# A change to a kernel

A Trainium2 kernel in Tile. Each change is traced through the code before it is run; then its result is given, and at the end why.

## The inputs

From the reference program:

~~~python
D_MODEL = 1024
BATCH = 1
SEQ = 256
DEPTH = 1
EPS = 1e-6
POOL_WINDOWS = (2, 4, 8, 16)
N_POOL_GROUPS = len(POOL_WINDOWS)
POOL_WIDTH = D_MODEL // 2
POOL_GC = POOL_WIDTH // N_POOL_GROUPS
HEAD_DIM = 64
N_Q_HEADS = (D_MODEL // 2) // HEAD_DIM
N_KV_HEADS = 2
GROUP = N_Q_HEADS // N_KV_HEADS
ATTN_WIDTH = N_Q_HEADS * HEAD_DIM
KV_WIDTH = N_KV_HEADS * HEAD_DIM
WINDOW = 128
BLOCK = 128
NEG_INF = -1e30
ROPE_THETA = 500000.0
ROT_DIM = HEAD_DIM // 4
N_BRANCHES = 2
GATE_WIDTH = N_BRANCHES * D_MODEL
IN_SPLITS = (POOL_WIDTH, POOL_WIDTH + ATTN_WIDTH, POOL_WIDTH + ATTN_WIDTH + KV_WIDTH,
             POOL_WIDTH + ATTN_WIDTH + 2 * KV_WIDTH)
IN_WIDTH = POOL_WIDTH + ATTN_WIDTH + 2 * KV_WIDTH + GATE_WIDTH
D_FF = 4 * D_MODEL
DEPTH_2 = 2
GRID_W = 64
CTX_LEN = 256
N_MIXERS = 3
FFN_HIDDEN = -(-8 * D_MODEL // (3 * 256)) * 256
CONV_WIDTH = 3
MLA_HEADS = D_MODEL // 64
MLA_Q_LORA = 3 * D_MODEL // 4
MLA_KV_LORA = D_MODEL // 4
MLA_NOPE = 64
MLA_ROPE = 32
def setup_inputs(seed=0):
    out = dict(first_inputs(seed))
    for name, value in second_inputs(seed + 1).items():
        if name != "x":
            out[name + "_2"] = value
    return out
def setup_inputs(seed=0):
    import zlib
    import numpy as np
    out = dict(_drawn_inputs(seed))
    spreads = {}
    factors = {'b_in': 3.151,
     'attn_sinks': 4.764,
     'ctx_2': 24.871,
     'norm_mix_g_2': 6.808,
     'norm_ffn_g_2': 64.0,
     'conv_b_2': 64.0,
     'mla_q_norm_g_2': 64.0,
     'mla_w_q_up_2': 10.459,
     'mla_kv_norm_g_2': 64.0,
     'mla_qn_nope_g_2': 64.0,
     'mla_qn_rope_g_2': 64.0,
     'mla_kn_nope_g_2': 64.0,
     'mla_kn_rope_g_2': 64.0,
     'c_ctx_2': 3.572,
     'mla_w_in_2': 2.849,
     'mla_w_kv_up_2': 2.822,
     'mla_w_out_2': 2.831}
    for name, (base, spread) in spreads.items():
        noise = np.random.default_rng([zlib.crc32(name.encode()), seed]).standard_normal(out[name].shape)
        drawn = base * np.exp(spread * noise) if base else spread * noise
        out[name] = jnp.asarray(drawn.astype(out[name].dtype))
    for name, factor in factors.items():
        out[name] = (out[name] * factor).astype(out[name].dtype)
    return out
~~~

## The kernel

This version passes the check below. Parts that the changes do not touch are left out, as marked.

~~~python
import math
from contextlib import ExitStack
import numpy as np
import concourse.bass as bass
import concourse.tile as tile
from concourse import mybir
from concourse._compat import with_exitstack
from concourse.masks import make_identity
F32 = mybir.dt.float32
F32R = mybir.dt.float32r
BF16 = mybir.dt.bfloat16
AF = mybir.ActivationFunctionType
ALU = mybir.AluOpType
AX = mybir.AxisListType
D = 1024
KC = 8
T = 256
EPS = 1e-6
FF = 2816
FC = FF // 128
NEG = -1e30
def _groups(total, step):
    return [(i, min(step, total - i)) for i in range(0, total, step)]
class Weight:
    def __init__(self, name, w, cw, nk):
        K, M = w.shape
        kcs = _groups(K // 128, nk)
        self.name, self.cw, self.nk = name, cw, K // 128
        self.tiles = []
# ... lines 30 to 41 left out
    def __init__(self):
        self.cols, self.n, self.at = [], 0, {}
    def add(self, name, a):
        a = a.reshape(128, -1)
        self.at[name] = (self.n, a.shape[1])
        self.cols.append(a)
        self.n += a.shape[1]
    def vec(self, name, v):
        self.add(name, v.reshape(-1, 128).T)
    def row(self, name, v):
        v = v.reshape(1, -1)
        self.add(name, np.broadcast_to(v, (128, v.shape[1])))
    def array(self):
        return np.ascontiguousarray(np.concatenate(self.cols, axis=1))
def _interleave(a, b, n):
    K = a.shape[0]
    return np.stack([a.reshape(K, -1, n), b.reshape(K, -1, n)], axis=2).reshape(K, -1)
def _layout(inp):
    f32 = np.float32
    W = {}
    def weight(name, w, cw=256, nk=4):
        W[name] = Weight(name, w, cw, nk)
# ... lines 64 to 116 left out
    col = np.tile(np.arange(64, dtype=f32), 4)
# ... lines 118 to 127 left out
    def tok(a):
        return np.ascontiguousarray(a[0].T.reshape(KC, 128, T).transpose(1, 0, 2).reshape(128, KC * T))
# ... lines 130 to 134 left out
def body(ctx: ExitStack, tc, W, pack, pack1, small_d, small1_d, mod_d, cs_d, x_d, ctx_d, out_d):
    nc = tc.nc
    PSUM = bass.MemoryType.PSUM
    const = ctx.enter_context(tc.tile_pool(name="const", bufs=1))
    wp = ctx.enter_context(tc.tile_pool(name="wp", bufs=4))
    xp = ctx.enter_context(tc.tile_pool(name="xp", bufs=9))
    sp = ctx.enter_context(tc.tile_pool(name="sp", bufs=2))
    tiny = ctx.enter_context(tc.tile_pool(name="tiny", bufs=3))
    mm = ctx.enter_context(tc.tile_pool(name="mm", bufs=6, space=PSUM))
    ms = ctx.enter_context(tc.tile_pool(name="ms", bufs=2, space=PSUM))
    nm = [0]
    pin = tc.keep_in_program_order
    def name(s):
        nm[0] += 1
        return f"{s}_{nm[0]}"
    def bank():
        return mm.tile([128, 512], F32, tag="mm", name=name("mm"))
    def misc():
        return ms.tile([128, 512], F32, tag="ms", name=name("ms"))
    def scratch(n=512, tag="s", bufs=3):
        return sp.tile([128, n], F32, tag=tag, name=name(tag), bufs=bufs)
    def small(n, tag="t"):
        return tiny.tile([128, n], F32, tag=tag, name=name(tag))
    warm = const.tile([128, 1], F32, name="warm")
    nc.vector.memset(warm, 0.0)
    nc.scalar.copy(warm, warm)
    sm = const.tile([128, pack.n], F32, name="sm")
    h = const.tile([128, KC, 2 * T], F32, name="h")
    xv = x_d.rearrange("p (c t) -> p c t", c=KC)
    g1 = pack.at["g_mix_pre"][0] + KC
    nc.scalar.dma_start(out=sm[:, 0:g1], in_=small_d[:, 0:g1])
    for i in range(4):
        nc.sync.dma_start(out=h[:, 2 * i : 2 * i + 2, 0:T], in_=xv[:, 2 * i : 2 * i + 2, :])
    b1p = tc.tile_pool(name="b1p", bufs=1)
    modp = tc.tile_pool(name="modp", bufs=1)
    mp = modp.__enter__()
    b1 = b1p.__enter__()
    sm1 = b1.tile([128, pack1.n], F32, name="sm1")
    def cst(n, i=None, cnt=1):
        t, p = (sm, pack) if n in pack.at else (sm1, pack1)
        o, k = p.at[n]
        return t[:, o : o + k] if i is None else t[:, o + i : o + i + cnt]
    ident = const.tile([128, 128], F32, name="ident")
    make_identity(nc, ident)
    ident32 = const.tile([128, 128], F32, name="ident32")
    nc.vector.tensor_scalar(out=ident32, in0=ident, scalar1=32.0, scalar2=None, op0=ALU.mult)
    ones = const.tile([128, 128], F32, name="ones")
    nc.vector.memset(ones, 1.0)
    onesr = const.tile([128, 128], F32R, name="onesr")
    nc.vector.tensor_copy(onesr, ones)
    mhalf = const.tile([128, 16], F32, name="mhalf")
    nc.vector.memset(mhalf, -0.5)
    def split(hi, lo, src):
        nc.scalar.copy(hi, src)
        nc.vector.tensor_tensor(out=lo, in0=src, in1=hi.bitcast(F32), op=ALU.subtract)
    def load(w, g, i=None):
        out = []
        for off, n, cols in W[w].tiles[g] if i is None else [W[w].tiles[g][i]]:
            sz = n * cols
            raw = wp.tile([128, sz], F32, tag="wr", name=name("wr"), bufs=3)
            nc.sync.dma_start(out=raw, in_=W[w].ap[off : off + 128 * sz].rearrange("(p c) -> p c", p=128))
            hi = wp.tile([128, sz], F32R, tag="wh", name=name("wh"))
            lo = wp.tile([128, sz], F32R, tag="wl", name=name("wl"))
            split(hi, lo, raw)
            hv, lv = (t.rearrange("p (k c) -> p k c", k=n) for t in (hi, lo))
            out += [(hv[:, k, :], lv[:, k, :]) for k in range(n)]
        return out
    def acc(o, pairs, start, stop):
        for i, (a, b) in enumerate(pairs):
            nc.tensor.matmul(o, a, b, start=start and i == 0, stop=stop and i == len(pairs) - 1, skip_group_check=True)
    def feat(ks, X, outs, seen=None):
        seen = set() if seen is None else seen
        for k in range(len(ks)):
            feat_k(ks, k, X, outs, seen)
    def feat_k(ks, k, X, outs, seen):
        (wh, wl), (xh, xl) = ks[k], X[k]
        for m, (o, b) in enumerate(outs):
            c = slice(m * 128, (m + 1) * 128)
            acc(o, ((wh[:, c], xh), (wh[:, c], xl), (wl[:, c], xh)), b not in seen, k == len(ks) - 1)
            seen.add(b)
    def toks(ks, X, outs):
        seen = set()
        for k, (wh, wl) in enumerate(ks):
            xh, xl = X[k]
            for o, b, t0 in outs:
                s = slice(t0, t0 + 128)
                acc(o, ((xh[:, s], wh), (xl[:, s], wh), (xh[:, s], wl)), b not in seen, k == len(ks) - 1)
                seen.add(b)
    def feat2(w, g, X):
        b = bank()
        feat(load(w, g), X, [(b[:, 0:T], 0), (b[:, T : 2 * T], 0)])
        return b
    def chunks(pool, tag, n):
        res = []
        for i in range((n + 1) // 2):
            t = pool.tile([128, 2, 2 * T], F32R, tag=tag, name=name(tag))
            res += [(t[:, 0, j * T : (j + 1) * T], t[:, 1, j * T : (j + 1) * T]) for j in range(2)]
        return res[:n]
    class Stats:
        def __init__(self, n=KC // 2):
            self.bank, self.n, self.i = misc(), n, 0
        def add(self, p):
            sq = scratch()
            nc.scalar.activation(sq.rearrange("p (c t) -> p c t", c=2), p, AF.Square)
            last = self.i == self.n - 1
            if last:
                parts = [(ones, sq)]
            else:
                hi = sp.tile([128, 512], F32R, tag="sqh", name=name("sqh"))
                lo = sp.tile([128, 512], F32R, tag="sql", name=name("sql"))
                split(hi, lo, sq)
                parts = [(onesr, hi), (onesr, lo)]
            for j in range(2):
                acc(self.bank[:, 0:T], [(o, x[:, j * T : (j + 1) * T]) for o, x in parts],
                    self.i == 0 and j == 0, last and j == 1)
            self.i += 1
        def done(self):
            var, r = small(2, "var"), small(2, "r")
            for t in range(2):
                nc.vector.scalar_tensor_tensor(out=scratch(T, "y")[:, 0:128], in0=self.bank[:, t * 128 : (t + 1) * 128],
                                               scalar=EPS * D, in1=ident, op0=ALU.add, op1=ALU.mult,
                                               accum_out=var[:, t : t + 1])
            nc.gpsimd.tensor_tensor(out=r, in0=var, in1=mhalf[:, 0:2], op=ALU.pow)
            rb = misc()
            for t in range(2):
                nc.tensor.matmul(rb[:, t * 128 : (t + 1) * 128], r[:, t : t + 1].to_broadcast([128, 128]), ident32,
                                 start=t == 0, stop=True, skip_group_check=True)
            return rb[:, 0:T], r
    def pair(s, i):
        return h[:, 2 * i : 2 * i + 2, s * T : (s + 1) * T]
    def norm(s, st, dst, gain, shift):
        rb, _ = st.done()
        for c in range(KC):
            y = scratch(T, "y")
            nc.vector.scalar_tensor_tensor(out=y, in0=h[:, c, s * T : (s + 1) * T], scalar=gain(c), in1=rb,
                                           op0=ALU.mult, op1=ALU.mult)
            hi, lo = dst[c]
            nc.scalar.activation(hi, y, AF.Identity, bias=shift(c))
            nc.vector.scalar_tensor_tensor(out=lo, in0=y, scalar=shift(c), in1=hi.bitcast(F32),
                                           op0=ALU.add, op1=ALU.subtract)
    def post(src, st, gain, then):
        rb, _ = st.done()
        for c in range(KC):
            y = scratch(T, "y")
            nc.vector.scalar_tensor_tensor(out=y, in0=src[:, c, :], scalar=gain(c), in1=rb, op0=ALU.mult, op1=ALU.mult)
            (nc.gpsimd if c % 2 else nc.vector).tensor_tensor(out=lat(c), in0=lat(c), in1=y, op=ALU.add)
            then(c)
    def gained(X, c, gain):
        hi, lo = X[c]
        nc.scalar.activation(hi, lat(c), AF.Copy, scale=gain(c))
        nc.vector.scalar_tensor_tensor(out=lo, in0=lat(c), scalar=gain(c), in1=hi.bitcast(F32),
                                       op0=ALU.mult, op1=ALU.subtract)
    def lat(c):
        return h[:, c, 0:T]
    def con(c):
        return h[:, c, T : 2 * T]
    def full(pool, tag, n):
        res = []
        for i in range(n):
            t = pool.tile([128, 2, 2 * T], F32R, tag=tag, name=name(tag))
            res.append((t[:, 0, :], t[:, 1, :]))
        return res
    def half(X, s):
        return [(a[:, s * T : (s + 1) * T], b[:, s * T : (s + 1) * T]) for a, b in X]
    def wide(w, g, X):
        b = [bank(), bank()]
        feat(load(w, g), X, [(b[0], 0), (b[1], 1)])
        return b
    def by_stream(w, gs, X, order):
        ks = [load(w, g) for g in gs]
        bs = [[bank(), bank()] for g in gs]
        seen = [set() for g in gs]
        for s in order:
            xs = half(X, s)
            if s == order[0]:
                for k in range(len(xs)):
                    for i in range(len(gs)):
                        feat_k(ks[i], k, xs, [(b[:, s * T : (s + 1) * T], m) for m, b in enumerate(bs[i])], seen[i])
            else:
                for i in range(len(gs)):
                    feat(ks[i], xs, [(b[:, s * T : (s + 1) * T], m) for m, b in enumerate(bs[i])], seen[i])
            yield s, bs
    def residual(b, c, l, g, s):
        v = (lat, con)[s](c)
        nc.vector.scalar_tensor_tensor(out=v, in0=b, scalar=mod(l, s, g)(c), in1=v, op0=ALU.mult, op1=ALU.add)
    mods = [[const.tile([128, 48], F32, name=f"mod{l}{s}") for s in range(2)] for l in range(2)]
    cs = mp.tile([128, 2 * D], F32, name="cs")
    def mod_steps(l, g, streams):
        for c in range(KC):
            raw = mp.tile([128, D], F32, tag="mr", name=name("mr"), bufs=2)
            o = (8 * g + c) * 128
            nc.sync.dma_start(out=raw, in_=mod_d[l][o : o + 128, :])
            for s in streams:
                junk = mp.tile([128, D], BF16, tag="mj", name=name("mj"))
# ... lines 329 to 340 left out
    def background():
        for s in (1, 0):
            for g in range(2):
                yield from mod_steps(0, g, (s,))
        for g in range(2, 6):
            yield from mod_steps(0, g, (0, 1))
        for g in range(6):
            yield from mod_steps(1, g, (0, 1) if g < 2 else (0,))
    bg = background()
    made = set()
    def tick(n=1):
        for _ in range(n):
            next(bg, None)
    def finish(*what):
        while not made.issuperset(what):
            tick()
    def mod(l, s, g):
        return lambda c: mods[l][s][:, 8 * g + c : 8 * g + c + 1]
    def vec(n):
        return lambda c: cst(n, c)
    mix = b1.tile([128, KC, T], F32, name="mix")
    rs = b1.tile([128, T], F32, name="rs")
    rs2 = rs.unsqueeze(1).to_broadcast([128, 2, T])
    with tc.tile_pool(name="at", bufs=1) as at:
        X = chunks(xp, "x", KC)
# ... lines 366 to 371 left out
        qkv = at.tile([128, 2, 768], F32, name="qkv")
        st = Stats()
        for g in (2, 0, 1):
            b = bank()
            toks(first if g == 2 else load("w_in", 2 + g), X, [(b[:, 0:T], 0, 0), (b[:, T : 2 * T], 0, 128)])
            if g == 2:
# ... lines 378 to 381 left out
                rt = b1.tile([128, 2], F32, name="rt")
# ... lines 383 to 393 left out
        rp = at.tile([128, 4, 2, 10, 8], F32, name="rp", tag="difs")
        rope = [rp[:, i] for i in range(4)]
# ... lines 396 to 399 left out
        kd = at.tile([128, 2, 2, 2, 64], F32, name="kd")
# ... lines 401 to 403 left out
        u = at.tile([128, 4, T], F32, name="u", tag="PT0")
# ... lines 405 to 410 left out
        sums = at.tile([128, 2, 4, T], F32, name="sums", tag="sums")
        difs = at.tile([128, 4, T], F32, name="difs", tag="difs")
        cur = u
        for g in range(4):
# ... lines 415 to 418 left out
            d = difs[:, g, :]
            nc.gpsimd.tensor_scalar(out=d, in0=nxt[:, g, :], scalar1=0.5 / w, scalar2=None, op0=ALU.mult)
            nc.gpsimd.tensor_tensor(out=d[:, 0:16], in0=nxt[:, g, 0:16], in1=cst("icnt", 16 * g, 16), op=ALU.mult)
            nc.gpsimd.tensor_tensor(out=d, in0=d, in1=u[:, g, :], op=ALU.subtract)
            cur = nxt
        qT = at.tile([128, 4, T], F32, name="qT")
        kT = at.tile([128, 2, T], F32, name="kT")
        for i in (2, 0, 1):
            b = bank()
            for j in range(2):
                for t in range(2):
                    src = qkv[:, t, (2 * i + j) * 128 : (2 * i + j + 1) * 128] if i < 2 else kd[:, t, j]
                    if i == 2:
                        src = src.rearrange("p a d -> p (a d)")
                    nc.tensor.transpose(b[:, (2 * j + t) * 128 : (2 * j + t + 1) * 128], src, ident)
            dst = qT[:, 2 * i : 2 * i + 2, :] if i < 2 else kT
            nc.scalar.copy(dst.rearrange("p j t -> p (j t)"), b)
        nc.sync.dma_start(out=cs, in_=cs_d)
        nc.sync.dma_start(out=h[:, :, T : 2 * T], in_=ctx_d.rearrange("p (c t) -> p c t", c=KC))
        gates = at.tile([128, 16, T], F32, name="gates")
        def gate(g):
            b = feat2("w_in", 5 + g, X)
            nc.vector.tensor_tensor(out=gates[:, 2 * g : 2 * g + 2, :], in0=b.rearrange("p (c t) -> p c t", c=2),
                                    in1=rs2, op=ALU.mult)
        S = [at.tile([128, 8, 128], F32, name="S0"), at.tile([128, 8, 256], F32, name="S1", tag="sums")]
        def scores(qb):
            nk = 128 * (qb + 1)
            per = 512 // nk
            for h0 in range(0, 8, per):
                b = bank()
                bv = b.rearrange("p (h k) -> p h k", h=per)
                for j in range(per):
                    pr = (h0 + j) % 4
                    r = slice(64 * ((h0 + j) // 4), 64 * ((h0 + j) // 4) + 64)
                    nc.tensor.matmul(bv[:, j, :], qT[r, pr, qb * 128 : qb * 128 + 128], kT[r, pr // 2, 0:nk],
                                     start=True, stop=True)
                m = cst("mask", 256 - nk, nk).unsqueeze(1).to_broadcast([128, per, nk])
                nc.vector.scalar_tensor_tensor(out=S[qb][:, h0 : h0 + per, :], in0=bv, scalar=0.125, in1=m,
                                               op0=ALU.mult, op1=ALU.add)
        def softmax(qb):
            nk = 128 * (qb + 1)
            mx, den, es = small(8, "mx"), small(8, "den"), small(8, "es")
            nc.vector.tensor_reduce(out=mx, in_=S[qb], axis=AX.X, op=ALU.max)
            nc.vector.tensor_tensor(out=mx, in0=mx, in1=cst("sinks"), op=ALU.max)
            nc.vector.tensor_tensor(out=es, in0=cst("sinks"), in1=mx, op=ALU.subtract)
# ... lines 464 to 473 left out
        PT = [at.tile([128, 8, 1, 128], F32, name="PT0", tag="PT0"), at.tile([128, 8, 2, 128], F32, name="PT1")]
        def weigh(qb):
            nk = 128 * (qb + 1)
            per = 512 // nk
            for h0 in range(0, 8, per):
                b = bank()
                for j in range(4):
                    hd, kb = h0 + j // (qb + 1), j % (qb + 1)
                    nc.tensor.transpose(b[:, j * 128 : (j + 1) * 128], S[qb][:, hd, kb * 128 : kb * 128 + 128], ident)
                nc.scalar.copy(PT[qb][:, h0 : h0 + per].rearrange("p h b q -> p (h b q)"), b)
# ... lines 484 to 495 left out
        YA = chunks(xp, "x", 4)
# ... lines 497 to 514 left out
        DX = chunks(xp, "x", 4)
        for g in range(4):
            split(DX[g][0], DX[g][1], difs[:, g, :])
        (wh, wl), = load("w_pool", 0)
        YP = chunks(xp, "x", 4)
# ... lines 520 to 529 left out
        M = chunks(xp, "x", KC)
# ... lines 531 to 549 left out
    with tc.tile_pool(name="hid", bufs=12) as hid:
        X = chunks(xp, "x", KC)
        st1 = Stats()
        def then(c):
            gained(X, c, vec("g_mlp_pre"))
            if c % 2:
                st1.add(pair(0, c // 2))
        post(mix, st, vec("g_mix_post"), then)
        rb, _ = st1.done()
        nc.vector.tensor_copy(rs, rb)
        def mlp_up(b):
            r = scratch()
            nc.vector.scalar_tensor_tensor(out=r.rearrange("p (c t) -> p c t", c=2),
                                           in0=b.rearrange("p (c t) -> p c t", c=2), scalar=0.0, in1=rs2,
                                           op0=ALU.max, op1=ALU.mult)
            nc.scalar.activation(r, r, AF.Square)
            t = hid.tile([128, 2, 2 * T], F32R, tag="x", name=name("hid"))
            split(t[:, 0, :], t[:, 1, :], r)
            return [(t[:, 0, j * T : (j + 1) * T], t[:, 1, j * T : (j + 1) * T]) for j in range(2)]
        for i in range(2):
            H = []
# ... lines 571 to 581 left out
            if i == 1:
                finish((0, 1, 0), (0, 1, 1))
                X = full(xp, "x", KC)
# ... lines 585 to 604 left out
    with tc.tile_pool(name="hid2", bufs=14) as hid:
        norm(0, st1, half(X, 0), mod(0, 0, 1), mod(0, 0, 0))
        M = full(hid, "x", KC)
        def conv(c, bc, bu):
            z = hid.tile([128, 512], F32, tag="z", name=name("z"), bufs=2)
            nc.scalar.copy(z, bc)
            nc.vector.tensor_tensor(out=z, in0=bu, in1=z, op=ALU.mult)
            y = scratch()
            zv, yv = (a.rearrange("p (s t) -> p s t", s=2) for a in (z, y))
            nc.scalar.activation(y, z, AF.Identity, scale=cst("ck1", c), bias=cst("cb", c))
            nc.vector.scalar_tensor_tensor(out=yv[:, :, 1:T], in0=zv[:, :, 0 : T - 1], scalar=cst("ck0", c),
                                           in1=yv[:, :, 1:T], op0=ALU.mult, op1=ALU.add)
            nc.vector.scalar_tensor_tensor(out=yv[:, :, 0 : T - 1], in0=zv[:, :, 1:T], scalar=cst("ck2", c),
                                           in1=yv[:, :, 0 : T - 1], op0=ALU.mult, op1=ALU.add)
            return y
# ... lines 620 to 635 left out
        sts = [Stats(), None]
        def settle(b, i, l, g, s, st):
            for j in range(2):
                residual(b[j][:, s * T : (s + 1) * T], 2 * i + j, l, g, s)
            st.add(pair(s, i))
# ... lines 641 to 648 left out
        X = full(xp, "x", KC)
        for s, bs in by_stream("conv_out", (2, 3), M, (0, 1)):
            if s == 1:
                sts[1] = Stats()
                for g in range(2):
                    sts[1].add(pair(1, g))
            for i in range(2):
                settle(bs[i], 2 + i, 0, 2, s, sts[s])
            norm(s, sts[s], half(X, s), mod(0, s, 4), mod(0, s, 3))
        def swiglu(bg_, bu):
            s = scratch()
            nc.scalar.activation(s, bg_, AF.Silu)
            nc.vector.tensor_tensor(out=s, in0=bu, in1=s, op=ALU.mult)
            hh, = full(hid, "x", 1)
            split(hh[0], hh[1], s)
            return hh
        for i in range(2):
            H = []
            f0 = 0
            if i == 0:
                f0 = 2
                for s, bs in by_stream("ffn_in0", (0, 1), X, (0, 1)):
                    pass
                H = [swiglu(*b) for b in bs]
            for f in range(f0, FC // 2):
                H.append(swiglu(*wide("ffn_in0", i * (FC // 2) + f, X)))
                tick(2)
            finish((0, 0, 5), (0, 1, 5))
            if i:
                sts = [Stats(), None]
            for g in range(4 - 2 * i):
                b = wide(f"ffn_down0{i}", g, H)
                for j in range(2):
                    for s in range(2):
                        residual(b[j][:, s * T : (s + 1) * T], 2 * g + j, 0, 5, s)
                if i:
                    sts[0].add(pair(0, g))
                tick(2)
        finish(*[(1, s, g) for s in range(2) for g in range(6) if s == 0 or g < 2])
        X = full(xp, "x", KC)
        for s, bs in by_stream("ffn_down01", (2, 3), H, (0, 1)):
            if s == 1:
                sts[1] = Stats()
                for g in range(2):
                    sts[1].add(pair(1, g))
            for i in range(2):
                settle(bs[i], 2 + i, 0, 5, s, sts[s])
            norm(s, sts[s], half(X, s), mod(1, s, 1), mod(1, s, 0))
    modp.__exit__(None, None, None)
    SC = 96.0 ** -0.5
    with tc.tile_pool(name="mla", bufs=1) as at:
        def rpow(src, n, width, shape=None):
            nc.vector.tensor_scalar(out=src, in0=src, scalar1=1.0 / width, scalar2=EPS, op0=ALU.mult, op1=ALU.add)
            nc.gpsimd.tensor_tensor(out=src, in0=src, in1=mhalf[:, 0:n] if shape is None else
                                    mhalf[:, 0:n].rearrange("p (a b) -> p a b", b=shape), op=ALU.pow)
        def turned(b, hi, lo, gain):
            nc.scalar.activation(hi, b, AF.Copy, scale=gain)
            nc.vector.scalar_tensor_tensor(out=lo, in0=b, scalar=gain, in1=hi.bitcast(F32),
                                           op0=ALU.mult, op1=ALU.subtract)
        qlat = at.tile([128, 2, 768], F32, name="qlat", tag="PTh", bufs=2)
        qss = at.tile([128, 2, 3], F32, name="qss")
        for g in range(3):
            b = bank()
            toks(load("mla_q", g), X, [(b[:, 0:256], 0, 0), (b[:, 256:512], 0, 128)])
            nc.vector.tensor_copy(qlat[:, :, g * 256 : (g + 1) * 256], b.rearrange("p (t c) -> p t c", t=2))
            for t in range(2):
                sq = scratch(T, "y")
                nc.scalar.activation(sq, b[:, t * T : (t + 1) * T], AF.Square, accum_out=qss[:, t, g : g + 1])
        qsq = at.tile([128, 2], F32, name="qsq")
        nc.vector.tensor_reduce(out=qsq, in_=qss, axis=AX.X, op=ALU.add)
        rpow(qsq, 2, 768)
        kvl = at.tile([128, 4, 288], F32, name="kvl", tag="Ka")
        ssq = at.tile([128, 2, 4], F32, name="ssq")
        bs = [bank() for _ in range(4)]
        toks(load("mla_kv", 0), X, [(b[:, 0:288], i, 128 * i) for i, b in enumerate(bs)])
        for t in range(4):
            nc.vector.tensor_copy(kvl[:, t, :], bs[t][:, 0:288])
            for o, (a, e) in enumerate(((0, 256), (256, 288))):
                sq = scratch(T, "y")
                nc.scalar.activation(sq[:, 0 : e - a], bs[t][:, a:e], AF.Square, accum_out=ssq[:, o, t : t + 1])
        rpow(ssq[:, 0], 4, 256)
        rpow(ssq[:, 1], 4, 32)
        QX = chunks(xp, "x", 6)
        for t in range(2):
            nc.scalar.activation(qlat[:, t, :], qlat[:, t, :], AF.Copy, scale=qsq[:, t : t + 1])
        for c in range(6):
            b = misc()
            for t in range(2):
                nc.tensor.transpose(b[:, t * 128 : (t + 1) * 128], qlat[:, t, c * 128 : (c + 1) * 128], ident)
            turned(b[:, 0:T], *QX[c], cst("qng", c))
        KX = full(xp, "x", 2)
        for t in range(4):
            nc.scalar.activation(kvl[:, t, 0:256], kvl[:, t, 0:256], AF.Copy, scale=ssq[:, 0, t : t + 1])
        for c in range(2):
            b = misc()
            for t in range(4):
                nc.tensor.transpose(b[:, t * 128 : (t + 1) * 128], kvl[:, t, c * 128 : (c + 1) * 128], ident)
            turned(b, *KX[c], cst("kvng", c))
        def axial(x, n):
            tmp = at.tile([128, 2, 4, 32], F32, tag="rope", name="rope", bufs=2)[:, :, 0:n, :]
            co = cst("cos2").rearrange("p (t d) -> p t d", t=2)
            si = cst("sin2").rearrange("p (t d) -> p t d", t=2)
            for j in range(4):
                a, b = slice(8 * j, 8 * j + 8), slice(8 * (j ^ 1), 8 * (j ^ 1) + 8)
                nc.vector.tensor_tensor(out=tmp[:, :, :, a], in0=x[:, :, :, b],
                                        in1=si[:, :, a].unsqueeze(2).to_broadcast([128, 2, n, 8]), op=ALU.mult)
            nc.vector.tensor_tensor(out=x, in0=x, in1=co.unsqueeze(2).to_broadcast([128, 2, n, 32]), op=ALU.mult)
            nc.vector.tensor_tensor(out=x, in0=x, in1=tmp, op=ALU.add)
        kpe = at.tile([128, 4, 32], F32, name="kpe")
        for t in range(4):
            nc.vector.scalar_tensor_tensor(out=kpe[:, t, :], in0=kvl[:, t, 256:288], scalar=ssq[:, 1, t : t + 1],
                                           in1=cst("krg"), op0=ALU.mult, op1=ALU.mult)
        axial(kpe[:, 0:2, :].unsqueeze(2), 1)
        zero = at.tile([128, 64], F32, name="zero")
        nc.vector.memset(zero, 0.0)
        Vs = []
        for i in range(2):
            v = [at.tile([128, 4, 2, 3, 64], F32R, name=f"V{i}{j}") for j in range(2)]
            for t in v:
                nc.vector.tensor_copy(t[:, :, :, 1, :], zero.unsqueeze(1).unsqueeze(1).to_broadcast([128, 4, 2, 64]))
            Vs.append(v)
        qgain = at.tile([96, 1], F32, name="qgain")
        nc.vector.tensor_scalar(out=qgain, in0=cst("qgain")[0:96], scalar1=SC, scalar2=None, op0=ALU.mult)
        OX = chunks(xp, "x", KC)
        Ks, Qs = {}, {}
        def project(hg):
            qb_ = [bank() for _ in range(2)]
            toks(load("mla_qup", hg), QX, [(b[:, 0:384], i, 128 * i) for i, b in enumerate(qb_)])
            qr = at.tile([128, 2, 2, 4], F32, name="qr", tag="qr", bufs=2)
            Qa = at.tile([128, 2, 4, 96], F32, name="Qa", tag="Qa")
            bvs = [b[:, 0:384].rearrange("p (h d) -> p h d", h=4) for b in qb_]
            for t, bv in enumerate(bvs):
                sv = scratch()[:, 0:384].rearrange("p (h d) -> p h d", h=4)
                nc.scalar.activation(sv, bv, AF.Square)
                nc.vector.tensor_reduce(out=qr[:, 0, t, :], in_=sv[:, :, 0:64], axis=AX.X, op=ALU.add)
                nc.vector.tensor_reduce(out=qr[:, 1, t, :], in_=sv[:, :, 64:96], axis=AX.X, op=ALU.add)
            rpow(qr[:, 0], 8, 64, 4)
            rpow(qr[:, 1], 8, 32, 4)
            yield
            for t, bv in enumerate(bvs):
                for o, (a, e) in enumerate(((0, 64), (64, 96))):
                    nc.vector.tensor_tensor(out=Qa[:, t, :, a:e], in0=bv[:, :, a:e],
                                            in1=qr[:, o, t, :].unsqueeze(2).to_broadcast([128, 4, e - a]),
                                            op=ALU.mult)
            qp = Qa[:, :, :, 64:96]
            nc.vector.tensor_tensor(out=qp, in0=qp, in1=cst("qrg").unsqueeze(1).unsqueeze(1).to_broadcast([128, 2, 4, 32]),
                                    op=ALU.mult)
            axial(qp, 4)
            ks = load("mla_kvup", hg)
            kr = at.tile([128, 4, 4], F32, name="kr", tag="kr", bufs=2)
            Ka = at.tile([128, 4, 4, 96], F32, name="Ka", tag="Ka")
            nc.gpsimd.tensor_copy(Ka[:, :, :, 64:96], kpe.unsqueeze(2).to_broadcast([128, 4, 4, 32]))
            Ks[hg], Qs[hg] = Ka, Qa
            for u_ in range(2):
                yield
                kb = [bank() for _ in range(2)]
                toks(ks, KX, [(b, i, 128 * (2 * u_ + i)) for i, b in enumerate(kb)])
                bvs = [b.rearrange("p (h d) -> p h d", h=4) for b in kb]
                for i, bv in enumerate(bvs):
                    t = 2 * u_ + i
                    sv = scratch(T, "y").rearrange("p (h d) -> p h d", h=4)
                    nc.scalar.activation(sv, bv[:, :, 0:64], AF.Square)
                    nc.vector.tensor_reduce(out=kr[:, t, :], in_=sv, axis=AX.X, op=ALU.add)
                    vh, vl = (v[:, t, :, 0:3:2, :] for v in Vs[hg % 2])
                    split(vh, vl, bv[:, :, 64:128].rearrange("p (a b) d -> p a b d", a=2))
                rpow(kr[:, 2 * u_ : 2 * u_ + 2, :], 8, 64, 4)
                for i, bv in enumerate(bvs):
                    t = 2 * u_ + i
                    nc.vector.tensor_tensor(out=Ka[:, t, :, 0:64], in0=bv[:, :, 0:64],
                                            in1=kr[:, t, :].unsqueeze(2).to_broadcast([128, 4, 64]), op=ALU.mult)
        def turn(p):
            Ka, Qa = Ks[p // 2], Qs[p // 2]
            kts = []
            b = bank()
            for i in range(2):
                for t in range(2):
                    nc.tensor.transpose(b[0:96, (2 * i + t) * 128 : (2 * i + t + 1) * 128],
                                        Qa[:, t, 2 * (p % 2) + i, :], ident)
            qt = at.tile([96, 2, 512], F32R, name="QT", tag="QT", bufs=2)
            turned(b[0:96, :], qt[:, 0, :], qt[:, 1, :], qgain)
            for i in range(2):
                b = bank()
                for t in range(4):
                    nc.tensor.transpose(b[0:96, t * 128 : (t + 1) * 128], Ka[:, t, 2 * (p % 2) + i, :], ident)
                kt = at.tile([96, 2, 512], F32R, name="KT", tag="KT", bufs=4)
                turned(b[0:96, :], kt[:, 0, :], kt[:, 1, :], cst("kgain")[0:96])
                kts.append(kt)
            return qt, kts
        def scores(n):
            p, i, t = n // 4, n // 2 % 2, n % 2
            qt, kts = turned_[p]
            kt = kts[i]
            b = bank()
            q = slice(i * T + t * 128, i * T + (t + 1) * 128)
            acc(b, ((qt[:, 0, q], kt[:, 0, :]), (qt[:, 0, q], kt[:, 1, :]), (qt[:, 1, q], kt[:, 0, :])), True, True)
            mx, den = small(1, "mx1"), small(1, "den1")
            nc.vector.tensor_reduce(out=mx, in_=b, axis=AX.X, op=ALU.max, negate=True)
            P = at.tile([128, 512], F32, name="P", tag="P", bufs=3)
# ... lines 847 to 853 left out
        def weigh(n):
            p, i, t = n // 4, n // 2 % 2, n % 2
            if t == 0:
                PTs[n // 2] = [at.tile([128, 4, T], F32R, name=x, tag=x, bufs=2) for x in ("PTh", "PTl")]
                if i == 0:
                    outs[p] = misc()
            ph, pl = PTs[n // 2]
            b = bank()
            for k in range(4):
                nc.tensor.transpose(b[:, k * 128 : (k + 1) * 128], Ps[n][:, k * 128 : (k + 1) * 128], ident)
            c = slice(t * 128, (t + 1) * 128)
            split(ph[:, :, c], pl[:, :, c], b.rearrange("p (k q) -> p k q", k=4))
        def values(n):
            p, i = n // 4, n // 2 % 2
            ph, pl = PTs[n // 2]
            vh, vl = Vs[p // 2 % 2]
            bo = outs[p]
            for k in range(4):
                v1, v2 = (v[:, k, p % 2, i : i + 2, :].rearrange("p a d -> p (a d)") for v in (vh, vl))
                acc(bo[:, 0:T], ((v1, ph[:, k, :]), (v1, pl[:, k, :]), (v2, ph[:, k, :])),
                    i == 0 and k == 0, i == 1 and k == 3)
            if i == 1:
                split(*OX[p], bo[:, 0:T])
        Ps, PTs, outs, turned_ = {}, {}, {}, {}
        for _ in project(0):
            pass
        turned_[0] = turn(0)
        turned_[1] = turn(1)
        ahead = None
        mb = []
        def project_out(k):
            if k == 0:
                mb.extend(bank() for _ in range(4))
            (wh, wl), = load("mla_out", 0, k)
            for g in range(4):
                xh, xl = OX[k]
                for j in range(2):
                    c = slice((2 * g + j) * 128, (2 * g + j + 1) * 128)
                    acc(mb[g][:, j * T : (j + 1) * T], ((wh[:, c], xh), (wh[:, c], xl), (wl[:, c], xh)),
                        k == 0 and j == 0, k == KC - 1)
        for n in range(32 + 3):
            hg, j = n // 8, n % 8
            if n < 32:
                scores(n)
                if j == 1 and hg > 0:
                    turned_[2 * hg + 1] = turn(2 * hg + 1)
                if j == 2 and hg < 3:
                    ahead = project(hg + 1)
                if j >= 2 and hg < 3:
                    next(ahead, None)
                if j == 6 and hg < 3:
                    turned_[2 * hg + 2] = turn(2 * hg + 2)
            if 0 <= n - 2 < 32:
                weigh(n - 2)
# ... lines 908 to 912 left out
        project_out(7)
        st = Stats()
        for g in range(4):
            for j in range(2):
                residual(mb[g][:, j * T : (j + 1) * T], 2 * g + j, 1, 2, 0)
            st.add(pair(0, g))
    with tc.tile_pool(name="hid3", bufs=11) as hid:
        X = chunks(xp, "x", KC)
        norm(0, st, X, mod(1, 0, 4), mod(1, 0, 3))
        H = chunks(hid, "x", FC)
        for f in range(FC):
            b = feat2("ffn_in1", f, X)
            s = scratch(T, "y")
            nc.scalar.activation(s, b[:, 0:T], AF.Silu)
            nc.vector.tensor_tensor(out=s, in0=b[:, T : 2 * T], in1=s, op=ALU.mult)
            split(H[f][0], H[f][1], s)
        ov = out_d.rearrange("p (c t) -> p c t", c=KC)
        for g in range(4):
            b = feat2("ffn_down1", g, H)
            for j in range(2):
                residual(b[:, j * T : (j + 1) * T], 2 * g + j, 1, 5, 0)
            nc.scalar.dma_start(out=ov[:, 2 * g : 2 * g + 2, :], in_=h[:, 2 * g : 2 * g + 2, 0:T])
def kernel(**inputs):
    import concourse.bacc as _bacc
    from concourse.bass_utils import run_bass_kernel_spmd as _run
    inp = {n: np.asarray(v) for n, v in inputs.items() if not n.startswith("diff_")}
    W, pack, pack1, modt, cs, xt, ct = _layout(inp)
    nc = _bacc.Bacc("TRN2", target_bir_lowering=False, num_devices=1)
    arrays = {}
    def dram(n, a):
        arrays[n] = np.ascontiguousarray(a)
        return nc.dram_tensor(n, a.shape, mybir.dt.from_np(a.dtype), kind="ExternalInput").ap()
    for w in W.values():
        w.ap = dram(f"w_{w.name}_dram", w.array)
    small_d = dram("small_dram", pack.array())
    small1_d = dram("small1_dram", pack1.array())
    mod_d = [dram(f"mod{l}_dram", m) for l, m in enumerate(modt)]
    cs_d = dram("cs_dram", cs)
    x_d = dram("x_dram", xt)
    ctx_d = dram("ctx_dram", ct)
    out_d = nc.dram_tensor("out_dram", (128, KC * T), F32, kind="ExternalOutput").ap()
    with tile.TileContext(nc) as tc:
        body(tc, W, pack, pack1, small_d, small1_d, mod_d, cs_d, x_d, ctx_d, out_d)
    r = _run(nc, [arrays], core_ids=[0])
    o = np.asarray(r.results[0]["out_dram"])
    return np.ascontiguousarray(o.reshape(128, KC, T).transpose(2, 1, 0).reshape(1, T, D))
~~~

## The check

Each version is built for the chip and then run in the instruction-level simulator with its race detector on. The run must end, and the outputs must be finite and agree with the reference within bounds. A version can fail by a data race, a semaphore race, a deadlock, NaN or inf, wrong values, a read of memory that it has not written, or a refusal by the build. The simulator fills memory that was never written with NaN and refuses most reads of bytes that still belong to an earlier tile. Tile gives a tile its slot at its first write; tiles of one tag take their slots in the order in which the code first writes them, while other ready work may be reordered; a deadlock over slots is found when the kernel is built.

## Change 1, to the kernel above

~~~diff
--- before.py
+++ after.py
@@ -1,5 +1,6 @@
 import math
 from contextlib import ExitStack
+from itertools import chain
 import numpy as np
 import concourse.bass as bass
 import concourse.tile as tile
@@ -159,13 +160,15 @@
     nc.vector.memset(warm, 0.0)
     nc.scalar.copy(warm, warm)
     sm = const.tile([128, pack.n], F32, name="sm")
-    h = const.tile([128, KC, 2 * T], F32, name="h")
+    h = const.tile([128, KC, T], F32, name="h")
     xv = x_d.rearrange("p (c t) -> p c t", c=KC)
     g1 = pack.at["g_mix_pre"][0] + KC
     nc.scalar.dma_start(out=sm[:, 0:g1], in_=small_d[:, 0:g1])
     for i in range(4):
-        nc.sync.dma_start(out=h[:, 2 * i : 2 * i + 2, 0:T], in_=xv[:, 2 * i : 2 * i + 2, :])
+        nc.sync.dma_start(out=h[:, 2 * i : 2 * i + 2, :], in_=xv[:, 2 * i : 2 * i + 2, :])
     b1p = tc.tile_pool(name="b1p", bufs=1)
+    hcp = tc.tile_pool(name="hcp", bufs=1)
+    hc = hcp.__enter__().tile([128, KC, T], F32, name="hc")
     modp = tc.tile_pool(name="modp", bufs=1)
     mp = modp.__enter__()
     b1 = b1p.__enter__()
@@ -261,12 +264,12 @@
                                  start=t == 0, stop=True, skip_group_check=True)
             return rb[:, 0:T], r
     def pair(s, i):
-        return h[:, 2 * i : 2 * i + 2, s * T : (s + 1) * T]
+        return (h, hc)[s][:, 2 * i : 2 * i + 2, :]
     def norm(s, st, dst, gain, shift):
         rb, _ = st.done()
         for c in range(KC):
             y = scratch(T, "y")
-            nc.vector.scalar_tensor_tensor(out=y, in0=h[:, c, s * T : (s + 1) * T], scalar=gain(c), in1=rb,
+            nc.vector.scalar_tensor_tensor(out=y, in0=(h, hc)[s][:, c, :], scalar=gain(c), in1=rb,
                                            op0=ALU.mult, op1=ALU.mult)
             hi, lo = dst[c]
             nc.scalar.activation(hi, y, AF.Identity, bias=shift(c))
@@ -285,9 +288,9 @@
         nc.vector.scalar_tensor_tensor(out=lo, in0=lat(c), scalar=gain(c), in1=hi.bitcast(F32),
                                        op0=ALU.mult, op1=ALU.subtract)
     def lat(c):
-        return h[:, c, 0:T]
+        return h[:, c, :]
     def con(c):
-        return h[:, c, T : 2 * T]
+        return hc[:, c, :]
     def full(pool, tag, n):
         res = []
         for i in range(n):
@@ -434,7 +437,7 @@
             dst = qT[:, 2 * i : 2 * i + 2, :] if i < 2 else kT
             nc.scalar.copy(dst.rearrange("p j t -> p (j t)"), b)
         nc.sync.dma_start(out=cs, in_=cs_d)
-        nc.sync.dma_start(out=h[:, :, T : 2 * T], in_=ctx_d.rearrange("p (c t) -> p c t", c=KC))
+        nc.sync.dma_start(out=hc, in_=ctx_d.rearrange("p (c t) -> p c t", c=KC))
         gates = at.tile([128, 16, T], F32, name="gates")
         def gate(g):
             b = feat2("w_in", 5 + g, X)
@@ -674,27 +677,23 @@
                 H.append(swiglu(*wide("ffn_in0", i * (FC // 2) + f, X)))
                 tick(2)
             finish((0, 0, 5), (0, 1, 5))
-            if i:
-                sts = [Stats(), None]
             for g in range(4 - 2 * i):
                 b = wide(f"ffn_down0{i}", g, H)
                 for j in range(2):
                     for s in range(2):
                         residual(b[j][:, s * T : (s + 1) * T], 2 * g + j, 0, 5, s)
-                if i:
-                    sts[0].add(pair(0, g))
                 tick(2)
         finish(*[(1, s, g) for s in range(2) for g in range(6) if s == 0 or g < 2])
         X = full(xp, "x", KC)
-        for s, bs in by_stream("ffn_down01", (2, 3), H, (0, 1)):
-            if s == 1:
-                sts[1] = Stats()
-                for g in range(2):
-                    sts[1].add(pair(1, g))
+        for s, bs in by_stream("ffn_down01", (2, 3), H, (1, 0)):
+            sts[s] = Stats()
+            for g in range(2):
+                sts[s].add(pair(s, g))
             for i in range(2):
                 settle(bs[i], 2 + i, 0, 5, s, sts[s])
             norm(s, sts[s], half(X, s), mod(1, s, 1), mod(1, s, 0))
     modp.__exit__(None, None, None)
+    hcp.__exit__(None, None, None)
     SC = 96.0 ** -0.5
     with tc.tile_pool(name="mla", bufs=1) as at:
         def rpow(src, n, width, shape=None):
@@ -705,39 +704,21 @@
             nc.scalar.activation(hi, b, AF.Copy, scale=gain)
             nc.vector.scalar_tensor_tensor(out=lo, in0=b, scalar=gain, in1=hi.bitcast(F32),
                                            op0=ALU.mult, op1=ALU.subtract)
-        qlat = at.tile([128, 2, 768], F32, name="qlat", tag="PTh", bufs=2)
-        qss = at.tile([128, 2, 3], F32, name="qss")
-        for g in range(3):
-            b = bank()
-            toks(load("mla_q", g), X, [(b[:, 0:256], 0, 0), (b[:, 256:512], 0, 128)])
-            nc.vector.tensor_copy(qlat[:, :, g * 256 : (g + 1) * 256], b.rearrange("p (t c) -> p t c", t=2))
-            for t in range(2):
-                sq = scratch(T, "y")
-                nc.scalar.activation(sq, b[:, t * T : (t + 1) * T], AF.Square, accum_out=qss[:, t, g : g + 1])
-        qsq = at.tile([128, 2], F32, name="qsq")
-        nc.vector.tensor_reduce(out=qsq, in_=qss, axis=AX.X, op=ALU.add)
-        rpow(qsq, 2, 768)
-        kvl = at.tile([128, 4, 288], F32, name="kvl", tag="Ka")
+        kvl = at.tile([128, 4, 288], F32, name="kvl", tag="Ka", bufs=2)
         ssq = at.tile([128, 2, 4], F32, name="ssq")
-        bs = [bank() for _ in range(4)]
-        toks(load("mla_kv", 0), X, [(b[:, 0:288], i, 128 * i) for i, b in enumerate(bs)])
-        for t in range(4):
-            nc.vector.tensor_copy(kvl[:, t, :], bs[t][:, 0:288])
-            for o, (a, e) in enumerate(((0, 256), (256, 288))):
-                sq = scratch(T, "y")
-                nc.scalar.activation(sq[:, 0 : e - a], bs[t][:, a:e], AF.Square, accum_out=ssq[:, o, t : t + 1])
+        ks = load("mla_kv", 0)
+        for ts in ((2, 3), (0, 1)):
+            bs = [bank() for _ in ts]
+            toks(ks, X, [(b[:, 0:288], t, 128 * t) for t, b in zip(ts, bs)])
+            for t, b in zip(ts, bs):
+                nc.vector.tensor_copy(kvl[:, t, :], b[:, 0:288])
+                for o, (i, e) in enumerate(((0, 256), (256, 288))):
+                    sq = scratch(T, "y")
+                    nc.scalar.activation(sq[:, 0 : e - i], b[:, i:e], AF.Square, accum_out=ssq[:, o, t : t + 1])
         rpow(ssq[:, 0], 4, 256)
         rpow(ssq[:, 1], 4, 32)
-        QX = chunks(xp, "x", 6)
-        for t in range(2):
-            nc.scalar.activation(qlat[:, t, :], qlat[:, t, :], AF.Copy, scale=qsq[:, t : t + 1])
-        for c in range(6):
-            b = misc()
-            for t in range(2):
-                nc.tensor.transpose(b[:, t * 128 : (t + 1) * 128], qlat[:, t, c * 128 : (c + 1) * 128], ident)
-            turned(b[:, 0:T], *QX[c], cst("qng", c))
-        KX = full(xp, "x", 2)
-        for t in range(4):
+        KX = [full(at, f"kx{i}", 1)[0] for i in range(2)]
+        for t in (2, 3, 0, 1):
             nc.scalar.activation(kvl[:, t, 0:256], kvl[:, t, 0:256], AF.Copy, scale=ssq[:, 0, t : t + 1])
         for c in range(2):
             b = misc()
@@ -745,7 +726,7 @@
                 nc.tensor.transpose(b[:, t * 128 : (t + 1) * 128], kvl[:, t, c * 128 : (c + 1) * 128], ident)
             turned(b, *KX[c], cst("kvng", c))
         def axial(x, n):
-            tmp = at.tile([128, 2, 4, 32], F32, tag="rope", name="rope", bufs=2)[:, :, 0:n, :]
+            tmp = at.tile([128, 2, 4, 32], F32, tag="rope", name="rope")[:, :, 0:n, :]
             co = cst("cos2").rearrange("p (t d) -> p t d", t=2)
             si = cst("sin2").rearrange("p (t d) -> p t d", t=2)
             for j in range(4):
@@ -759,6 +740,26 @@
             nc.vector.scalar_tensor_tensor(out=kpe[:, t, :], in0=kvl[:, t, 256:288], scalar=ssq[:, 1, t : t + 1],
                                            in1=cst("krg"), op0=ALU.mult, op1=ALU.mult)
         axial(kpe[:, 0:2, :].unsqueeze(2), 1)
+        qlat = at.tile([128, 2, 768], F32, name="qlat", tag="Ka", bufs=2)
+        qss = at.tile([128, 2, 3], F32, name="qss")
+        for g in range(3):
+            b = bank()
+            toks(load("mla_q", g), X, [(b[:, 0:256], 0, 0), (b[:, 256:512], 0, 128)])
+            nc.vector.tensor_copy(qlat[:, :, g * 256 : (g + 1) * 256], b.rearrange("p (t c) -> p t c", t=2))
+            for t in range(2):
+                sq = scratch(T, "y")
+                nc.scalar.activation(sq, b[:, t * T : (t + 1) * T], AF.Square, accum_out=qss[:, t, g : g + 1])
+        qsq = at.tile([128, 2], F32, name="qsq")
+        nc.vector.tensor_reduce(out=qsq, in_=qss, axis=AX.X, op=ALU.add)
+        rpow(qsq, 2, 768)
+        QX = chunks(xp, "x", 6)
+        for t in range(2):
+            nc.scalar.activation(qlat[:, t, :], qlat[:, t, :], AF.Copy, scale=qsq[:, t : t + 1])
+        for c in range(6):
+            b = misc()
+            for t in range(2):
+                nc.tensor.transpose(b[:, t * 128 : (t + 1) * 128], qlat[:, t, c * 128 : (c + 1) * 128], ident)
+            turned(b[:, 0:T], *QX[c], cst("qng", c))
         zero = at.tile([128, 64], F32, name="zero")
         nc.vector.memset(zero, 0.0)
         Vs = []
@@ -771,7 +772,7 @@
         nc.vector.tensor_scalar(out=qgain, in0=cst("qgain")[0:96], scalar1=SC, scalar2=None, op0=ALU.mult)
         OX = chunks(xp, "x", KC)
         Ks, Qs = {}, {}
-        def project(hg):
+        def queries(hg):
             qb_ = [bank() for _ in range(2)]
             toks(load("mla_qup", hg), QX, [(b[:, 0:384], i, 128 * i) for i, b in enumerate(qb_)])
             qr = at.tile([128, 2, 2, 4], F32, name="qr", tag="qr", bufs=2)
@@ -794,13 +795,14 @@
             nc.vector.tensor_tensor(out=qp, in0=qp, in1=cst("qrg").unsqueeze(1).unsqueeze(1).to_broadcast([128, 2, 4, 32]),
                                     op=ALU.mult)
             axial(qp, 4)
+            Qs[hg] = Qa
+        def keys(hg):
             ks = load("mla_kvup", hg)
             kr = at.tile([128, 4, 4], F32, name="kr", tag="kr", bufs=2)
-            Ka = at.tile([128, 4, 4, 96], F32, name="Ka", tag="Ka")
+            Ka = at.tile([128, 4, 4, 96], F32, name="Ka", tag="Ka", bufs=2)
             nc.gpsimd.tensor_copy(Ka[:, :, :, 64:96], kpe.unsqueeze(2).to_broadcast([128, 4, 4, 32]))
-            Ks[hg], Qs[hg] = Ka, Qa
+            Ks[hg] = Ka
             for u_ in range(2):
-                yield
                 kb = [bank() for _ in range(2)]
                 toks(ks, KX, [(b, i, 128 * (2 * u_ + i)) for i, b in enumerate(kb)])
                 bvs = [b.rearrange("p (h d) -> p h d", h=4) for b in kb]
@@ -816,6 +818,7 @@
                     t = 2 * u_ + i
                     nc.vector.tensor_tensor(out=Ka[:, t, :, 0:64], in0=bv[:, :, 0:64],
                                             in1=kr[:, t, :].unsqueeze(2).to_broadcast([128, 4, 64]), op=ALU.mult)
+                yield
         def turn(p):
             Ka, Qa = Ks[p // 2], Qs[p // 2]
             kts = []
@@ -875,9 +878,12 @@
             if i == 1:
                 split(*OX[p], bo[:, 0:T])
         Ps, PTs, outs, turned_ = {}, {}, {}, {}
-        for _ in project(0):
+        for work in (keys(0), queries(0)):
+            for _ in work:
+                pass
+        turned_[0] = turn(0)
+        for _ in keys(1):
             pass
-        turned_[0] = turn(0)
         turned_[1] = turn(1)
         ahead = None
         mb = []
@@ -898,7 +904,7 @@
                 if j == 1 and hg > 0:
                     turned_[2 * hg + 1] = turn(2 * hg + 1)
                 if j == 2 and hg < 3:
-                    ahead = project(hg + 1)
+                    ahead = chain(queries(hg + 1), keys(hg + 1)) if hg else queries(1)
                 if j >= 2 and hg < 3:
                     next(ahead, None)
                 if j == 6 and hg < 3:
@@ -931,7 +937,7 @@
             b = feat2("ffn_down1", g, H)
             for j in range(2):
                 residual(b[:, j * T : (j + 1) * T], 2 * g + j, 1, 5, 0)
-            nc.scalar.dma_start(out=ov[:, 2 * g : 2 * g + 2, :], in_=h[:, 2 * g : 2 * g + 2, 0:T])
+            nc.scalar.dma_start(out=ov[:, 2 * g : 2 * g + 2, :], in_=h[:, 2 * g : 2 * g + 2, :])
 def kernel(**inputs):
     import concourse.bacc as _bacc
     from concourse.bass_utils import run_bass_kernel_spmd as _run
~~~

### Trace

1. The hunks in order.
 - Import: `chain`.
 - `h` goes from `[128, KC, 2*T]` to `[128, KC, T]`. A new pool `hcp` holds `hc` `[128, KC, T]`, entered before `modp` and `b1`. `pair`, `norm`, `lat`, `con`, the x and context DMAs and the output DMA are re-indexed.
 - Second ffn: the early `Stats` block goes; `by_stream("ffn_down01", ..., (1, 0))` makes `sts[s]` per stream. `hcp.__exit__` follows `modp.__exit__`.
 - mla head: `kvl` first, tag `Ka` with two slots, token blocks (2,3) then (0,1), two banks at a time. `KX` moves from `xp` to tags `kx0`, `kx1`. `rope` drops to one slot. `qlat` moves after `kpe`, from tag `PTh` to `Ka`.
 - `project` is split into `queries` and `keys`, the yield in `keys` moves to the end of each half, and `keys(1)` runs before the loop.

2. Pool nesting. Enter order is `hcp`, `modp`, `b1`; the printed exits are `modp`, then `hcp`. The exit of `b1` is in no printed line; it was entered after `modp` before as well. The new pool lies outside both, so the printed part of the stack stays last-in first-out.

3. Does anything touch `hc` after `hcp.__exit__`? Later calls are `residual(..., 1, 2, 0)`, `pair(0, g)`, `norm(0, ...)`, `residual(..., 1, 5, 0)` and the store of `h`. `(lat, con)[s](c)` calls only `lat` for s=0, and `(h, hc)[s]` indexes only the tuple. Who writes `hc`? `nc.sync.dma_start(out=hc, ...)` fills all 8×256 columns, where the old one filled `h[:, :, T : 2 * T]`. Printed readers with s=1 all come later. Left-out lines could name `h` directly; they are not guessed at.

4. `by_stream` with order (1, 0). First pass s=1: `xs = half(X, 1)`, outputs `b[:, 256:512]`. At k=0, `b not in seen` gives start on the first matmul of each bank, which clears the whole bank's bits. Second pass s=0 finds `seen` full, so it has no start: columns 0:256 have clear bits, overwrite at k=0, then add. The Trainium skill's PSUM page allows exactly that, `first_mm` only on the first matmul there with disjoint columns. The mirror of the old order holds.

5. Stats counts. For s=1: `Stats()`, then `pair(1,0)`, `pair(1,1)`, and `settle` adds pairs 2 and 3. That is four adds, with `last` at i=3. Were pairs 0 and 1 finished? The i=1 loop has `range(4 - 2*i)`, g=0,1, and applies `residual` for both streams beforehand. For s=0 the same happens, once each, since the early `sts[0].add` was removed. Is `sts` a list of two? `sts = [Stats(), None]` earlier in the same function remains. `ms` order is stats1, rb1, stats0, rb0 over two slots: stats0 takes the slot of stats1, whose last read is in `done()` of norm 1, and rb0 waits for the reads of rb1. No wait points forward.

6. Gates: `norm(1, ..., mod(1,1,1), mod(1,1,0))` now runs first. `finish` includes `(1, 1, g)` for g<2 before it. Closed.

7. `X` slots: eight `xp` tiles of 4096 bytes. Stream 1's half is written first and takes the slot, stream 0's half follows in the same tile. The kv `toks` on t=2,3 read columns 256:512, and t=0,1 read 0:256; both halves are written by the two norms.

8. Weights of `mla_kv`: `ks` is now read by two `toks` calls. With more than four tiles in four `wh` slots, the first could be released only once the second pass has read it. The tile count is set in the left-out `_layout`. With K=1024 there are 8 chunks, and any nk of 2 or more gives at most four tiles. The default is nk=4, giving two. No printed line shows a cycle.

9. Tag `Ka`, two slots, first writes in order: kvl (A), qlat (B), Ka0 (A), Ka1 (B), Ka2 (A), Ka3 (B). Ka0 needs kvl's last readers, the `KX` transposes and `kpe`, all earlier. Ka1 in `keys(1)` needs qlat's transposes, earlier. Ka2 is written at hg=1, n=11, and needs `turn(1)`, run before the loop. Ka3 at n=19 needs `turn(3)`, at n=9. All releases precede.

10. Generators. hg=0: `queries(1)` takes part one at j=2 and the rest at j=3; `turn(2)` at j=6 finds `Qs[1]`, and `Ks[1]` from the prologue. hg=1: j=2 is queries part one; j=3 is part two plus keys half 0; j=4 is half 1; j=5 ends. `turn(4)` at j=6 finds both. `next(ahead, None)` absorbs the end. `Qa` has one slot: Qa1 at n=3 follows `turn(1)`, Qa2 at n=11 follows `turn(3)` at n=9.

11. Values buffers: keys half 0 now comes at j=3 instead of j=4. `keys(2)` writes `Vs[0]` at n=11, while `values(7)` reads `Vs[0]`. Could that read be traced after the write? The call is in left-out lines, but `range(32 + 3)` makes the last trip n=34, so `values(31)` has a lag of at most 3. At a constant lag of 3, `values(7)` falls at n=10, one trip earlier. `keys(3)` at n=19 against `values(15)` at n=18 is the same. `keys(1)` fills `Vs[1]`, untouched until then save for its zero strip. The margin has shrunk to one trip but holds.

12. PSUM slots in `mm`, six: at n=11 two banks of `queries` are read out before the two keys banks are traced; scores, turn and weigh add short-lived ones. `project_out` holds four, and `ahead` is idle from n=22. The kv head uses two and two. No new holder is kept open.

13. `KX`: `full(at, "kx0", 1)[0]` is a pair of 512-wide F32R views, the same shape as before. All four token blocks are scaled, transposed and turned before `keys(0)`. `xp` now needs 3 slots for QX and 4 for OX. QX writes follow every read of X.

14. Space during mla. `PTh` 2×(6144−4096) = −4096; `Ka` +6144; `rope` −1024; kx +8192; `hc` gone −8192. Net +1024. Summing: xp 36864, sp 17408, const without sm 11076, mla 97348 (PTh and PTl 16384, Ka 12288, kx 8192, rope 1024, Qa 3072, QT 8192, KT 16384, P 6144, V 24576, smalls 1092), wp 11×4096 = 45056. That is 207752 of about 212,800, leaving about 5,000 for `sm` and the tiny tiles. The earlier version had about 6,100. `pack.n` is left out; the printed persistent names (two 64-wide tables, two 32-wide rows, 8-wide vectors) suggest a few hundred columns, 1 to 2 KiB. Larger wp tiles of 4608 bytes would have left the passing code only about 450 bytes, less than the 768 those tables and rows take. The sum is tight but appears to fit. Before mla, 8192+8192 equals the old 16384.

15. Names: the loop's `i, e` replace `a, e`; `ks` inside `keys` is local; `axial` is defined before its first call. The mask, gain and `ssq` indices are unchanged per t.

16. Weighing: the riskiest new access is the earlier write of `Vs[0]` at n=11, closed by `range(32 + 3)`, which bounds the lag at 3. The space total and the unseen tile count of `mla_kv` remain as residual risk. The forecast is a pass.

Verdict before the run: it passes the check (chance of passing: 84 in 100).

### Result

The version passed the check.

## Why change 1 passed

A near version deadlocked:

~~~text
DeadlockException: Deadlock detected!
Tile Ka_10025 (needed by I-10026, InstTensorCopy from kernel.py::803) is waiting for a slot of tag 'Ka' (without tag= or offset=, a tile's tag is its name) of pool 'mla' (bufs=2); all of that tag's slots are held by Ka_9293, Ka_9464.
Tile kx_1460_9000 (needed by I-9017, InstActivation from kernel.py::704) is waiting for a slot of tag 'kx' of pool 'mla' (bufs=1); all of that tag's slots are held by kx_1459_8999.
Tile wh_1562_9595 (needed by I-9597, InstTensorCopy from kernel.py::191) is waiting for a slot of tag 'wh' of pool 'wp' (bufs=4); all of that tag's slots are held by wh_1504_9288, wh_1531_9459, wh_1556_9583, wh_1559_9589.
[cut]
~~~

From that version to this one:

~~~diff
--- before.py
+++ after.py
@@ -718,5 +718,5 @@
         rpow(ssq[:, 0], 4, 256)
         rpow(ssq[:, 1], 4, 32)
-        KX = full(at, "kx", 2)
+        KX = [full(at, f"kx{i}", 1)[0] for i in range(2)]
         for t in (2, 3, 0, 1):
             nc.scalar.activation(kvl[:, t, 0:256], kvl[:, t, 0:256], AF.Copy, scale=ssq[:, 0, t : t + 1])
@@ -741,5 +741,5 @@
                                            in1=cst("krg"), op0=ALU.mult, op1=ALU.mult)
         axial(kpe[:, 0:2, :].unsqueeze(2), 1)
-        qlat = at.tile([128, 2, 768], F32, name="qlat", tag="PTh", bufs=2)
+        qlat = at.tile([128, 2, 768], F32, name="qlat", tag="Ka", bufs=2)
         qss = at.tile([128, 2, 3], F32, name="qss")
         for g in range(3):
~~~

The place most easily broken is `KX`. The pool is opened with `bufs=1`, and both `KX` tiles must live together: `toks(ks, KX, ...)` in `keys` reads `KX[0]` and then `KX[1]` for each half, up to `keys(3)`. `KX = [full(at, f"kx{i}", 1)[0] for i in range(2)]` gives each its own tag, `kx0` and `kx1`, so each has a slot.

The near version used `full(at, "kx", 2)`: two tiles, one tag, one slot. Its message shows exactly this: `kx_1460_9000`, needed by I-9017, an `InstActivation` (the `hi` write in `turned`), waits while `kx_1459_8999` holds the slot. That holder is released only after the key matmuls of later groups, which also need the second tile, so the wait closes on itself.

The waits for `Ka_10025` and `wh_1562_9595` are likely downstream. Keys cannot be computed, so `Ka` and weight tiles stay held.

The other differing line moves `qlat` from `PTh` to `Ka`. Nothing in the printed part of the message, which is cut, blames `PTh`, and in order kvl, qlat, Ka0, Ka1 every `Ka` slot is freed before reuse. The deciding rule comes from code and message: tiles alive together under one tag need that many slots.

On a chip. No chip run of this version is shown, and a pass in the simulator leaves that open.

The trace in hindsight. The forecast was right. Steps 9 to 13 carry it, but step 13 compared only the shape of `KX` and its readers; it never tested the two live tiles against `bufs=1`, which step 1 had only noted as "tags `kx0`, `kx1`". The recount agrees: the `Ka` order, n=11 and n=19, the net +1024, and 207752 of about 212,800 with about 5,000 left. Step 8 rested on the left-out `_layout`, step 11 on an unseen call of `values` bounded by `range(32 + 3)`, step 14 on a guess at `pack.n`, and steps 2 and 3 on unseen lines. The pass settles the space doubt, the tile count of `mla_kv` and the slot waits for the build.

To carry over. When tiles move into a pool with `bufs=1`, count how many of one tag are alive together, up to the last reader of the first, and compare that with the tag's slots.
